# A change to a kernel

A Trainium2 kernel in raw Bass. Each change is traced through the code before it is run; then its result is given, and at the end why.

## The inputs

From the reference program:

~~~python
D_MODEL = 1024
BATCH = 1
SEQ = 256
DEPTH = 2
ATT_HEAD_DIM = D_MODEL // 16
FOX_HEADS = 4
MLSTM_HEADS = 4
MLSTM_HEAD_DIM = D_MODEL // 8
MOBA_HEADS = 4
FOX_W = FOX_HEADS * ATT_HEAD_DIM
MLSTM_W = MLSTM_HEADS * MLSTM_HEAD_DIM
MOBA_W = MOBA_HEADS * ATT_HEAD_DIM
MIX_W = FOX_W + MLSTM_W + MOBA_W
IN_SPLITS = [FOX_W, FOX_W, FOX_W, FOX_HEADS,
             MLSTM_W, MLSTM_W, MLSTM_W, MLSTM_HEADS, MLSTM_HEADS, MLSTM_W,
             MOBA_W, MOBA_W, MOBA_W]
IN_W = sum(IN_SPLITS)
ROPE_DIM = ATT_HEAD_DIM // 4
ROPE_THETA = 500000.0
Q_BLOCK = 128
MLSTM_CHUNK = 128
CONV_WIDTH = 4
MOBA_BLOCK = 256
MOBA_TOPK = 3
N_GROUPS = 4
EXPERTS_PER_GROUP = 8
N_EXPERTS = N_GROUPS * EXPERTS_PER_GROUP
EXPERT_TOPK = 2
D_EXPERT = 512
MOE_BLOCK = 128
ALPHA = (2 * DEPTH) ** 0.25
BETA = (8 * DEPTH) ** -0.25
EPS = 1e-5
kernel_name = 'hymba_fox_mlstm_moba_hmoe_deepnorm'
_drawn_inputs = setup_inputs
def setup_inputs(seed: int = 0) -> dict:
    key = jax.random.key(seed)
    ks = jax.random.split(key, 24)
    nrm = lambda k, shape, scale: jax.random.normal(k, shape, jnp.float32) * scale
    L, D = DEPTH, D_MODEL
    return {
        'x': nrm(ks[0], (BATCH, SEQ, D), 1.0),
        'positions': jnp.broadcast_to(jnp.arange(SEQ, dtype=jnp.int32)[None, :], (BATCH, SEQ)),
        'w_in': nrm(ks[1], (L, D, IN_W), D ** -0.5),
        'b_fox_f': 1.0 + nrm(ks[2], (L, FOX_HEADS), 0.1),
        'b_mlstm_i': nrm(ks[3], (L, MLSTM_HEADS), 0.1),
        'b_mlstm_f': 3.0 + nrm(ks[4], (L, MLSTM_HEADS), 0.5),
        'conv_w': nrm(ks[5], (L, CONV_WIDTH, 2 * MLSTM_W), CONV_WIDTH ** -0.5),
        'g_fox': 1.0 + nrm(ks[6], (L, FOX_W), 0.1),
        'g_mlstm': 1.0 + nrm(ks[7], (L, MLSTM_W), 0.1),
        'g_moba': 1.0 + nrm(ks[8], (L, MOBA_W), 0.1),
        'w_out': nrm(ks[9], (L, MIX_W, D), MIX_W ** -0.5 * BETA),
        'ln1_g': 1.0 + nrm(ks[10], (L, D), 0.1),
        'ln1_b': nrm(ks[11], (L, D), 0.02),
        'w_grp': nrm(ks[12], (L, D, N_GROUPS), D ** -0.5),
        'b_grp': nrm(ks[13], (L, N_GROUPS), 0.01),
        'w_exp_router': nrm(ks[14], (L, D, N_GROUPS, EXPERTS_PER_GROUP), D ** -0.5),
        'b_exp_router': nrm(ks[15], (L, N_GROUPS, EXPERTS_PER_GROUP), 0.01),
        'w_gate': nrm(ks[16], (L, N_EXPERTS, D, D_EXPERT), D ** -0.5),
        'w_up': nrm(ks[17], (L, N_EXPERTS, D, D_EXPERT), D ** -0.5),
        'w_down': nrm(ks[18], (L, N_EXPERTS, D_EXPERT, D), D_EXPERT ** -0.5 * BETA),
        'ln2_g': 1.0 + nrm(ks[19], (L, D), 0.1),
        'ln2_b': nrm(ks[20], (L, D), 0.02),
    }
def setup_inputs(seed=0):
    import zlib
    import numpy as np
    out = dict(_drawn_inputs(seed))
    spreads = {}
    factors = {'b_fox_f': 3.953, 'b_mlstm_i': 64.0, 'b_grp': 39.542, 'b_exp_router': 15.067}
    for name, (base, spread) in spreads.items():
        noise = np.random.default_rng([zlib.crc32(name.encode()), seed]).standard_normal(out[name].shape)
        drawn = base * np.exp(spread * noise) if base else spread * noise
        out[name] = jnp.asarray(drawn.astype(out[name].dtype))
    for name, factor in factors.items():
        out[name] = (out[name] * factor).astype(out[name].dtype)
    return out
~~~

## The kernel

This version passes the check below. Parts that the changes do not touch are left out, as marked.

~~~python
from contextlib import ExitStack
import math
import concourse.bass as bass
from concourse import mybir
ALU = mybir.AluOpType
ACT = mybir.ActivationFunctionType
F32 = mybir.dt.float32
BF16 = mybir.dt.bfloat16
I32 = mybir.dt.int32
AXX = mybir.AxisListType.X
P = 128
SEQ, D, DEPTH = 256, 1024, 2
TT = SEQ // P
KT = D // P
FH, FD = 4, 64
MH, MD = 4, 128
CONV = 4
ROPE_HALF = 8
NG, EG, NE, DE = 4, 8, 32, 512
FT = DE // P
SLOTS = 64
EXTRA = 8
WIDE = 2 * SEQ + SLOTS
ALPHA = (2 * DEPTH) ** 0.25
EPS = 1e-5
BIG = 1e30
CH = 512
# ... lines 28 to 30 left out
COLS = [[(0, 512)], [(512, 772), (2308, 2316)], [(2828, 3340)], [(3340, 3596)], [(772, 1284)],
# ... lines 32 to 38 stand in the diff
    def __call__(self, ins):
# ... lines 40 to 59 left out
def mixer_order():
# ... lines 61 to 64 left out
    for c in range(8):
# ... lines 66 to 71 left out
        if c == 5:
            for tap in range(CONV - 1, -1, -1):
# ... lines 74 to 80 left out
def build(nc, A, out):
    ctx = ExitStack()
    with ctx:
        def sb(name, shape, dt=F32):
            return ctx.enter_context(nc.sbuf_tensor(name, shape, dt))
        def sem(name):
            return ctx.enter_context(nc.semaphore(name))
        ring = sb("ring", [P, 8, KT * CH])
        x = sb("xres", [P, TT, D])
        arena = sb("arena", [P, 5120])
        bufa = arena[:, 0:2048]
        bufe = arena[:, 2048:3072]
# ... lines 93 to 99 stand in the diff
        Wm = sb("Wm", [P, 3 * P])
        catT = sb("catT", [P, SEQ])
        gpad = sb("gpad", [P, TT, P])
        ident = sb("ident", [P, P])
# ... lines 104 to 107 left out
        alpha_i = sb("alpha_i", [P, P])
        iota_f = sb("iota_f", [P, 2 * SEQ])
# ... lines 110 to 112 left out
        iot8 = sb("iot8", [1, EXTRA * NE])
# ... lines 114 to 120 stand in the diff
        ang = sb("ang", [P, TT, ROPE_HALF])
        kk = sb("kk", [P, TT, ROPE_HALF])
        ang_s = sb("ang_s", [P, TT, ROPE_HALF])
# ... lines 124 to 134 stand in the diff
        z12 = sb("z12", [P, TT, 12])
# ... lines 136 to 151 left out
        g4 = sb("g4", [P, TT, NG])
        e4 = sb("e4", [P, TT, NG])
        d4 = sb("d4", [P, TT, NG])
# ... lines 155 to 178 left out
        tabf = sb("tabf", [1, 48])
# ... lines 180 to 186 stand in the diff
        wrow = bufb[:, 512:1024].rearrange("p (k t) -> p k t", k=2)
# ... lines 188 to 191 left out
        xs = arena[:, 0:KT * WIDE].rearrange("p (k s) -> p k s", k=KT)
        xg = [[piece.rearrange("p (k s) -> p k s", k=KT) for piece in two] for two in
# ... lines 194 to 202 left out
        iota_i = bufc[:, 0:2 * SEQ].bitcast(I32)
        desc_i = bufc[:, 512:512 + NE].bitcast(I32)
        iot8_i = bufc[0:1, 1024:1024 + EXTRA * NE].bitcast(I32)
        w2 = Pm[:, 0, 0:SEQ]
        ps = [ctx.enter_context(nc.psum_tensor(f"ps{i}", [P, 512], F32)) for i in range(8)]
        x_in, pos_in = sem("x_in"), sem("pos_in")
# ... lines 209 to 215 stand in the diff
        trig = sem("trig")
# ... lines 217 to 220 left out
        tr_bank = sem("tr_bank")
        tr_dve, tr_act = sem("tr_dve"), sem("tr_act")
# ... lines 223 to 225 left out
        cw_tr, cw_ready = sem("cw_tr"), sem("cw_ready")
# ... lines 227 to 235 left out
        stats_ready, normed, scaled = sem("stats_ready"), sem("normed"), sem("scaled")
        x_done = [sem(f"x_done{tt}") for tt in range(TT)]
        logits = sem("logits")
# ... lines 239 to 243 left out
        windows_ready, hot_ready, tail_zero = sem("windows_ready"), sem("hot_ready"), sem("tail_zero")
        gathered, xs_dve, xs_act, xg_ready = sem("gathered"), sem("xs_dve"), sem("xs_act"), sem("xg_ready")
        gate_used, up_used, down_used = sem("gate_used"), sem("up_used"), sem("down_used")
# ... lines 247 to 252 left out
        def bc(ap, shape):
            return ap.to_broadcast(shape)
        def slot(s, n=CH):
            return ring[:, s, 0:KT * n].rearrange("p (k n) -> p k n", k=KT)
        @block.sync
        def _(sp):
            with nc.allow_non_contiguous_dma(reason="256 positions"):
                sp.dma_start(pos_i[:, :], A["positions"][0].rearrange("(t p) -> p t", p=P)).then_inc(pos_in, 16)
            sp.dma_start(x[:, :, :], A["x"][0].rearrange("(t p) d -> p t d", p=P)).then_inc(x_in, 16)
# ... lines 262 to 273 stand in the diff
                w = {"gate": "w_gate", "up": "w_up", "down": "w_down"}[part]
                for q in range(2):
                    rows = slice(e[q], e[q] + 1) if isinstance(e[q], int) else bass.ds(e[q], 1)
                    src = A[w][l].rearrange("e (p k) n -> e p (k n)", p=P)[rows]
                    sp.dma_start(ring[:, 2 * u + q, :],
                                 src.rearrange("a p n -> (a p) n")).then_inc(expert_in[u], 16)
            load_chunk(0, 0)
            load_chunk(0, 1)
            sp.wait_ge(par_issued, 1)
            done = 0
            for l in range(DEPTH):
                for c in range(0 if l else 2, 8):
                    if l > 0:
                        used, n = ((gate_used, done), (down_used, done_but_1), (up_used, done), (down_used, done))[c // 2]
                        sp.wait_ge(used, n)
                    load_chunk(l, c)
                for u, (part, e) in enumerate((("gate", (0, 1)), ("up", (0, 1)), ("gate", (2, 3)))):
                    sp.wait_ge(proj, NCHUNK * l + 2 * u + 2)
                    load_pair(l, u, part, e)
                for c in (8, 9):
                    sp.wait_ge(proj, NCHUNK * l + c - 1)
                    load_chunk(l, c)
                sp.wait_ge(proj, NCHUNK * l + 10)
                load_pair(l, 3, "down", (0, 1))
                sp.wait_ge(table_ready, l + 1)
                groups = sp.value_load(tabi[0:1, 40:41], min_val=NE // 8, max_val=(NE + EXTRA) // 8)
                def load_group(r0, count):
                    for i in range(3, 3 + count):
# ... lines 302 to 304 left out
                        e = [sp.value_load(tabi[0:1, bass.ds(2 * r0 + 2 * r + q, 1)], min_val=0, max_val=NE - 1)
                             for q in range(2)]
                        before, freed = load_at(i - 4) if i > 3 else (0, "up")
                        sp.wait_ge({"gate": gate_used, "up": up_used, "down": down_used}[freed], done + r0 + before + 1)
                        load_pair(l, (i + 2) % 4, part, e)
                sp.wait_ge(gate_used, done + 1)
                load_pair(l, 0, "up", (2, 3))
                with sp.Fori(0, groups - 1) as i:
                    load_group(4 * i, 12)
# ... lines 314 to 321 stand in the diff
        def _(pool):
# ... lines 323 to 327 left out
            st(g.memset(ident[:, :], 0.0))
            st(g.affine_select(out=ident[:, :], in_=ident[:, :], compare_op=ALU.not_equal, fill=1.0,
                               base=0, pattern=[[-1, P]], channel_multiplier=1))
            g.tensor_copy(identb[:, :], ident[:, :]).then_inc(ident_ready, 1)
# ... lines 332 to 339 left out
            g.iota(iota_i[:, :], pattern=[[1, 2 * SEQ]], base=0, channel_multiplier=0)
# ... lines 341 to 358 left out
            g.tensor_scalar(alpha_i[:, :], ident[:, :], ALPHA, None, ALU.mult).then_inc(consts_ready, 1)
# ... lines 360 to 369 stand in the diff
                    u = bqk[:, tt, :].rearrange("p (h d) -> p h d", d=FD)
# ... lines 371 to 384 left out
                def pick(r, dynamic, only=range(2)):
                    for q in only:
                        i = bass.ds(2 * dynamic + q, 1) if dynamic is not None else slice(2 * r + q, 2 * r + q + 1)
                        at = pool.value_load(tabw[0:1, i], min_val=0, max_val=2 * SEQ)
                        last = g.tensor_copy(xg[r % 2][q], xs[:, :, bass.ds(at, SLOTS)])
                    last.then_inc(xg_ready, 1)
                def pick_rows():
                    pool.wait_ge(windows_ready, l + 1)
                    pool.wait_ge(tail_zero, l + 1)
                    pool.wait_ge(xs_dve, KT // 2 * (l + 1))
                    pool.wait_ge(xs_act, KT // 2 * (l + 1))
# ... lines 396 to 401 left out
                    done = pool.value_load(tabi[0:1, 41:42], min_val=0, max_val=DEPTH * (NE + EXTRA) // 2)
                    with pool.Fori(0, 2 * groups - 1) as i:
                        r = pool.snap(2 * i + 2)
                        for b in range(2):
                            pool.wait_ge(up_used, done + 2 * i + (b + 1))
# ... lines 407 to 410 left out
                for q in range(2):
# ... lines 412 to 436 stand in the diff
            with act.Fori(0, DEPTH) as l:
# ... lines 438 to 453 stand in the diff
                    if c in (4, 5):
                        return
                    chunk(c)
                    if c == 0:
                        a.activation(kf[:, :, :].rearrange("p c t -> p (c t)"), ps[1][:, :], ACT.Copy).then_inc(read_act, 1)
                    elif c == 1:
                        a.activation(v[:, 1, 0:256], ps[3][:, 0:256], ACT.Copy)
                        a.activation(z12[:, 1, :], ps[3][:, 256:268], ACT.Copy).then_inc(read_act, 1)
                        act.wait_ge(az_ready, l + 1)
                        st(a.activation(ls[:, :, :], az[:, :, :], ACT.Exp))
                        a.activation(az[:, :, :], ls[:, :, :], ACT.Ln, bias=1.0).then_inc(ln_ready, 1)
                    elif c == 2:
# ... lines 466 to 471 stand in the diff
                        a.activation(sg[:, 0, :], ps[2][:, :], ACT.Sigmoid)
                        a.activation(sg[:, 1, :], ps[3][:, :], ACT.Sigmoid).then_inc(read_act, 1)
                def attend(it):
                    if it < HEADS:
                        j, b = it, it % 2
                        act.wait_ge(maxed, HEADS * l + j + 1)
                        if kind(j) == "mlstm":
                            if mlstm_up_to(j) > 1:
                                act.wait_ge(prod_done, MLS * l + mlstm_up_to(j) - 1)
                            a.activation(Wm[:, 0:P], ps[7][:, 0:P], ACT.Exp, bias=nmx[:, j % 4, 0:1])
                            a.activation(em[:, j % 4, :], em[:, j % 4, :], ACT.Exp)
                            a.activation(Wm[:, P:3 * P], ps[7][:, P:3 * P], ACT.Exp, bias=nmx[:, j % 4, 1:2]).then_inc(wexp_done, 1)
                        else:
# ... lines 485 to 488 left out
                            a.activation(Pm[:, b, 0:P], ps[4][:, 0:P], ACT.Exp, bias=nmx[:, j % 4, 0:1],
                                         accum_out=stat[:, j % 4, 0:1])
                            a.activation(Pm[:, b, P:3 * P], ps[4][:, P:3 * P], ACT.Exp, bias=nmx[:, j % 4, 1:2],
                                         accum_out=stat[:, j % 4, 1:2]).then_inc(exp_done, 1)
                    if 1 <= it <= HEADS:
# ... lines 494 to 497 left out
                        a.activation(PT[:, j % 2, :], ps[5][:, 0:3 * P], ACT.Copy).then_inc(pt_ready, 1)
# ... lines 499 to 505 left out
                for what, n, part in mixer_order():
# ... lines 507 to 514 left out
                    elif what == "ropek":
                        act.wait_ge(rope_tr, 2 * l + 2)
                        a.activation(kb[:, :, :].rearrange("p c t -> p (c t)"), ps[7][:, :], ACT.Copy).then_inc(kb_ready, 1)
# ... lines 518 to 521 left out
                                            accum_out=ms[:, tt, j:j + 1])
# ... lines 523 to 537 stand in the diff
                        for half in range(2):
                            last = a.activation(x[:, tt, half * CH:(half + 1) * CH], ps[2 * half + tt][:, :], ACT.Identity,
                                                bias=nmr[:, tt:tt + 1], scale=rstd[:, tt:tt + 1])
                        last.then_inc(normed, 1)
                normalise(0)
# ... lines 543 to 556 stand in the diff
                done = act.value_load(tabi[0:1, 41:42], min_val=0, max_val=DEPTH * (NE + EXTRA) // 2)
                first_pair = act.snap(done + 1)
                act.wait_ge(gate_used, first_pair)
                a.activation(sil, ps[4][:, :], ACT.Silu).then_inc(silued, 1)
                act.wait_ge(rows_ps, 2 * l + 2)
                a.activation(wrow.rearrange("p k t -> p (k t)"), ps[7][:, :], ACT.Copy).then_inc(rows_act, 1)
                with act.Fori(0, pairs - 1) as i:
                    n = act.snap(done + i)
                    act.wait_ge(gate_used, n + 2)
# ... lines 566 to 568 left out
                    a.activation(ym[:, CH:2 * CH], ps[7][:, :], ACT.Copy).then_inc(y_act, 1)
                end = act.snap(done + pairs)
                act.wait_ge(down_used, end)
                a.activation(ym[:, CH:2 * CH], ps[7][:, :], ACT.Copy).then_inc(y_act, 1)
# ... lines 573 to 575 left out
        def _(dve):
# ... lines 577 to 584 stand in the diff
            st(d.tensor_tensor(ang[:, :, :], bc(pos_f[:, :].unsqueeze(2), [P, TT, ROPE_HALF]),
# ... lines 586 to 598 left out
            st(d.tensor_scalar(kk[:, :, :], ang_c[:, :, :], math.pi, -2 * math.pi, ALU.is_gt, ALU.mult))
# ... lines 600 to 617 stand in the diff
                dve.wait_ge(consts_ready, 1)
                def chunk(c):
                    dve.wait_ge(proj, NCHUNK * l + c + 1)
                def conv(q, j):
                    back = CONV - 1 - j
                    if back == 0:
                        chunk(4 + q)
                    for c in range(MH):
                        u = ps[2 * q + c // 2][:, (c % 2) * SEQ:(c % 2 + 1) * SEQ]
                        w = cw[:, j * 8 + 4 * q + c:j * 8 + 4 * q + c + 1]
# ... lines 628 to 630 left out
                        else:
                            last = d.scalar_tensor_tensor(o[:, back:], u[:, 0:SEQ - back], w, o[:, back:],
# ... lines 633 to 653 left out
                def gates():
                    dve.wait_ge(read_dve, 7 * l + 2)
                    dve.wait_ge(read_act, 6 * l + 2)
                    dve.wait_ge(par_in, 16 * PAR_DMAS * (l + 1))
# ... lines 658 to 660 left out
                        last = d.tensor_scalar(az[:, :, h:h + 4], z12[:, :, c:c + 4], 0.0, None, ALU.max)
# ... lines 662 to 668 stand in the diff
                def attend(it):
# ... lines 670 to 687 left out
                    if it >= 2:
# ... lines 689 to 694 left out
                        else:
# ... lines 696 to 704 stand in the diff
                                                   rinv[:, j % 4, tt:tt + 1], None, ALU.mult)
                        last.then_inc(o_read, 1)
                lo, mi, hi = FH * FD, FH * FD + MH * MD, D
# ... lines 708 to 713 left out
                for what, n, part in mixer_order():
# ... lines 715 to 718 left out
                    elif what == "att":
# ... lines 720 to 723 left out
                        elif n == 12:
                            dve.wait_ge(rstd_ready, 6 * l + 1)
                            for tt in range(TT):
                                scale_heads(tt, 0, lo, FD, 0)
                                scale_heads(tt, mi, hi, FD, FH)
# ... lines 729 to 734 left out
                    elif what == "cat":
                        dve.wait_ge(cat_tr, l + 1)
                        d.tensor_copy(catT[:, :], ps[7][:, 0:SEQ]).then_inc(cat_ready, 1)
# ... lines 738 to 743 left out
                for tt in range(TT):
                    d.tensor_tensor(y[:, tt, lo:mi], y[:, tt, lo:mi], sg[:, tt, :], ALU.mult).then_inc(y_gated, 1)
# ... lines 746 to 748 left out
                for tt in range(TT):
# ... lines 750 to 757 stand in the diff
                        ready(tt, half)
                        last = d.bn_stats(bns[:, tt, half, :], ps[2 * half + tt][:, :])
                        if half == 1:
# ... lines 761 to 767 left out
                def mixed(tt, half):
                    if tt == 0:
                        dve.wait_ge(mix_half, 2 * l + half + 1)
                    else:
                        dve.wait_ge(proj, NCHUNK * l + 9 + half)
                layer_norm(0, mixed)
                evac_tr(l, 1)
                dve.wait_ge(logits, l + 1)
                st(d.tensor_tensor(lg[:, :, :], ps[5][:, 0:128].rearrange("p (t n) -> p t n", t=TT)[:, :, 0:36],
                                   bc(rb36[:, :].unsqueeze(1), [P, TT, 36]), ALU.add))
                st(d.tensor_reduce(gmx[:, :, :], lg[:, :, 0:NG], AXX, ALU.max))
                d.tensor_tensor(d4[:, :, :], lg[:, :, 0:NG], bc(gmx[:, :, :], [P, TT, NG]), ALU.subtract).then_inc(gdiff, 1)
                st(d.tensor_tensor(g4[:, :, :], lg[:, :, 0:NG], bc(gmx[:, :, :], [P, TT, NG]), ALU.is_equal))
                st(d.tensor_tensor(g4[:, :, :], g4[:, :, :], bc(desc[:, 0:NG].unsqueeze(1), [P, TT, NG]), ALU.mult))
                st(d.tensor_reduce(r1[:, :, :], g4[:, :, :], AXX, ALU.max))
                st(d.tensor_tensor(g4[:, :, :], g4[:, :, :], bc(r1[:, :, :], [P, TT, NG]), ALU.is_equal))
                st(d.tensor_scalar(g4[:, :, :], g4[:, :, :], -1.0, BIG, ALU.add, ALU.mult))
                for tt in range(TT):
                    last = d.tensor_tensor(emk[:, tt, :].rearrange("p (g e) -> p g e", g=NG),
                                           lg[:, tt, NG:36].rearrange("p (g e) -> p g e", g=NG),
                                           bc(g4[:, tt, :].unsqueeze(2), [P, NG, EG]), ALU.add)
# ... lines 789 to 807 left out
                def by_choice(of):
                    return of.unsqueeze(1).unsqueeze(1).to_broadcast([P, 2, TT, NE])
# ... lines 810 to 824 left out
                                                  ALU.is_equal, ALU.add)
# ... lines 826 to 832 stand in the diff
                    last = d.tensor_tensor(sel[:, k], oh[:, k], bc(starts[:, 0:NE].unsqueeze(1), [P, TT, NE]), ALU.mult)
# ... lines 834 to 869 left out
                d.tensor_scalar(tabw[:, NE:NE + EXTRA], tabx[:, :], 0.0, float(2 * SEQ), ALU.max, ALU.min)
# ... lines 871 to 880 left out
                d.memset(ym[:, 0:CH], 0.0).then_inc(y_dve, 1)
                d.memset(ym[:, CH:2 * CH], 0.0).then_inc(y_act, 1)
# ... lines 883 to 890 left out
                done = dve.value_load(tabi[0:1, 41:42], min_val=0, max_val=DEPTH * (NE + EXTRA) // 2)
                with dve.Fori(0, pairs) as i:
                    n = dve.snap(done + i)
# ... lines 894 to 905 left out
                    d.tensor_copy(ym[:, 0:CH], ps[6][:, :]).then_inc(y_dve, 1)
# ... lines 907 to 917 stand in the diff
            t = nc.tensor
            def keep_warm(bank, n, cols=CH, at=0):
                for _ in range(n):
                    t.matmul(ps[bank][:, at:at + cols], identb[:, :], bc(identb[:, 0:1], [P, cols]), start=True, stop=True)
            def transpose_rows(src, ready, n, idle=0):
                for tt in range(TT):
                    if tt == 1:
                        keep_warm(4, idle, P, P)
# ... lines 926 to 932 stand in the diff
            keep_warm(0, WARM_START)
            pe.wait_ge(x_in, 16)
            with pe.Fori(0, DEPTH) as l:
                def project(c, part):
# ... lines 937 to 943 left out
                    if c in (0, 4, 5):
                        j = part
                        for k in range(KT):
                            last = t.matmul(ps[b0 + j // 2][:, (j % 2) * SEQ:(j % 2 + 1) * SEQ],
                                            w[:, k, j * P:(j + 1) * P], xT[:, k, :], start=(k == 0), stop=(k == KT - 1))
                    else:
                        n = sum(b - a for a, b in COLS[c]) if c < 8 else CH
                        src = xT if c < 8 else yT
                        tt = part // 2
                        for k in range((part % 2) * KT // 2, (part % 2 + 1) * KT // 2):
                            last = t.matmul(ps[b0 + tt][:, 0:n], src[:, k, tt * P:(tt + 1) * P], w[:, k, 0:n],
                                            start=(k == 0 and c < 8), stop=(k == KT - 1))
# ... lines 956 to 962 left out
                pe.wait_ge(tr_act, 6 * l + 2)
# ... lines 964 to 969 left out
                def scores(j):
                    h = j % FH
                    at = slice(FD * (h % 2), FD * (h % 2 + 1))
# ... lines 973 to 1000 left out
                def attend(it):
                    if it < HEADS:
                        scores(it)
                    if 1 <= it <= HEADS:
# ... lines 1005 to 1011 left out
                        for q in range(3):
                            last = t.transpose(ps[5][:, q * P:(q + 1) * P], Pm[:, b, q * P:(q + 1) * P], ident[:, :])
# ... lines 1014 to 1032 left out
                def rope_blocks(o):
                    for c in range(2):
                        for tt in range(TT):
                            last = t.transpose(ps[7][:, c * SEQ + tt * P:c * SEQ + (tt + 1) * P],
                                               bqk[:, tt, o + c * P:o + (c + 1) * P], ident[:, :])
                    last.then_inc(rope_tr, 1)
                for what, n, part in mixer_order():
                    if what == "proj":
# ... lines 1041 to 1047 stand in the diff
                    elif what == "cum":
# ... lines 1049 to 1052 left out
                    elif what == "cat":
                        pe.wait_ge(gpad_ready, l + 1)
                        for tt in range(TT):
                            last = t.transpose(ps[7][:, tt * P:(tt + 1) * P], gpad[:, tt, :], ident[:, :])
# ... lines 1057 to 1060 left out
                        rope_blocks(0)
# ... lines 1062 to 1076 stand in the diff
                for c in (8, 9):
                    for part in range(4):
                        project(c, part)
                transpose_rows(x, normed, 4 * l + 3, WARM_NORM)
# ... lines 1081 to 1092 stand in the diff
                t.matmul(ps[4][0:NE, 0:P], mall[:, 1, :], bc(ones[:, :], [P, P]), start=False, stop=True).then_inc(counts, 1)
# ... lines 1094 to 1096 left out
                pe.wait_ge(cnt_ready, l + 1)
# ... lines 1098 to 1104 stand in the diff
                    if k >= 4:
                        pe.wait_ge((xs_dve, xs_act)[k % 2], KT // 2 * l + k // 2 - 1)
                    for tt in range(TT):
                        last = t.matmul(ps[4 + k % 4][:, :], x[:, tt, k:D:KT], hot[:, tt, :],
                                        start=(tt == 0), stop=(tt == TT - 1))
                    last.then_inc(gathered, 1)
                def combine(last_pair=False):
                    for tt in range(TT):
                        for half in range(2):
                            last = t.matmul(ps[2 * half + tt][:, :], wt[:, tt * P:(tt + 1) * P], ym[:, half * CH:(half + 1) * CH],
# ... lines 1115 to 1121 left out
                def spread(bank, i, rows):
                    for k in range(KT):
                        for q in range(2):
                            last = t.matmul(ps[bank][64 * q:64 * q + 64, :], rows[q][:, k, 0:SLOTS],
                                            slot(2 * (i % 4) + q)[:, k, :], start=(k == 0), stop=(k == KT - 1))
                    return last
                def turn(n):
                    pe.wait_ge(h_ready, n + 1)
                    for f in range(FT):
                        last = t.transpose(ps[5][:, f * P:(f + 1) * P], hid[:, f:DE:FT], ident[:, :])
# ... lines 1132 to 1136 left out
                def down(n, i):
                    pe.wait_ge(hT_ready, n + 1)
                    for f in range(FT):
                        for half in range(2):
                            for q in range(2):
                                w = ring[:, 2 * (i % 4) + q, :].rearrange("p (f n) -> p f n", f=FT)
                                last = t.matmul(ps[6 + half][64 * q:64 * q + 64, :], hT[:, f, 64 * q:64 * q + 64],
                                                w[:, f, half * CH:(half + 1) * CH], start=(f == 0), stop=(f == FT - 1))
                    last.then_inc(down_used, 1)
                def pair(gg, rr):
                    n = pe.snap(4 * gg + rr)
                    i = 2 + 3 * rr
                    rows = xg[(rr + 1) % 2]
# ... lines 1150 to 1152 left out
                    spread(4, i, rows).then_inc(gate_used, 1)
# ... lines 1154 to 1157 left out
                    spread(5, i + 2, rows).then_inc(up_used, 1)
# ... lines 1159 to 1164 left out
                spread(4, 0, first_rows).then_inc(gate_used, 1)
# ... lines 1166 to 1215 left out
~~~

## The check

Each version is built for the chip and then run in the instruction-level simulator with its race detector on. The run must end, and the outputs must be finite and agree with the reference within bounds. A version can fail by a data race, a semaphore race, a deadlock, NaN or inf, wrong values, a read of memory that it has not written, or a refusal by the build. The simulator fills memory that was never written with NaN and refuses most reads of bytes that still belong to an earlier tile.

## Change 1, to the kernel above

~~~diff
--- before.py
+++ after.py
@@ -32,7 +32,8 @@
         [(1284, 1796)], [(1796, 2308)], [(2316, 2828)]]
 DVE_READ = [1, 2, 3, 4, 5, 6, 7, 7]
 ACT_READ = [1, 2, 3, 4, 4, 4, 5, 6]
-PAR_DMAS = 11
+PAR_DMAS = 15
+GCOL, LN1, LN2, PRM = 32, 40, 56, 72
 class Steps:
     def __init__(self, eng, sem, base):
         self.eng, self.sem, self.base, self.n = eng, sem, base, 0
@@ -93,7 +94,6 @@
         bufb = sb("bufb", [P, 2048])
         bufc = sb("bufc", [P, 2048])
         bufd = sb("bufd", [P, 1024])
-        lnp = sb("lnp", [P, 2, D])
         qf, kf, qb, kb = (arena[:, 3072 + 512 * i:3584 + 512 * i].rearrange("p (c t) -> p c t", c=FH // 2)
                           for i in range(4))
         Pm = sb("Pm", [P, 2, 3 * P])
@@ -114,7 +114,7 @@
         pcol_i = sb("pcol_i", [P, 1], I32)
         pcol = sb("pcol", [P, 1])
         ones = sb("ones", [P, 1])
-        gb = sb("gb", [P, 2, KT])
+        ge = sb("ge", [P, 2, KT])
         pos_i = sb("pos_i", [P, TT], I32)
         pos_f = sb("pos_f", [P, TT])
         inv = sb("inv", [P, ROPE_HALF])
@@ -124,11 +124,10 @@
         ang_c = sb("ang_c", [P, TT, ROPE_HALF])
         cos = sb("cos", [P, TT, ROPE_HALF])
         sin = sb("sin", [P, TT, ROPE_HALF])
-        cwr = sb("cwr", [CONV * 8, P])
-        cw = sb("cw", [P, CONV * 8])
+        prm = sb("prm", [PRM, P])
+        cw = sb("cw", [P, PRM])
         bias12 = sb("bias12", [P, 12])
         rb36 = sb("rb36", [P, 36])
-        gcol = sb("gcol", [P, KT])
         wr = sb("wr", [P, KT, NG + NE])
         junk = sb("junk", [P, 4, TT, FD])
         junk_m = bufc[:, 0:1024].rearrange("p (t n) -> p t n", t=TT)
@@ -180,7 +179,8 @@
         tabi = sb("tabi", [1, 48], I32)
         total = sb("total", [1, 1])
         xT = bufa[:, :].rearrange("p (k t) -> p k t", k=KT)
-        y = lnp[:, :, :]
+        y = x[:, :, :]
+        lnp = ring[:, 0, 0:2 * D].rearrange("p (i n) -> p i n", i=2)
         v = bufb[:, :].rearrange("p (t n) -> p t n", t=TT)
         yT = bufb[:, :].rearrange("p (k t) -> p k t", k=KT)
         drow = bufb[:, 0:512].rearrange("p (k t) -> p k t", k=2)
@@ -209,7 +209,7 @@
         chunk_in = [sem(f"chunk_in{c}") for c in range(NCHUNK)]
         expert_in = [sem(f"expert_in{u}") for u in range(4)]
         par_issued = sem("par_issued")
-        par_in, ln_in = sem("par_in"), sem("ln_in")
+        par_in, wr_in, ln_in, ln_unit = sem("par_in"), sem("wr_in"), sem("ln_in"), sem("ln_unit")
         inv_ready, ident_ready = sem("inv_ready"), sem("ident_ready")
         consts_ready = sem("consts_ready")
         angles = sem("angles")
@@ -262,12 +262,12 @@
             def load_chunk(l, c):
                 s = slot(SLOT_OF[c])
                 if c >= 8:
-                    src = A["w_out"][l].rearrange("(p k) n -> p k n", k=KT)[:, :, (c - 8) * CH:(c - 7) * CH]
+                    src = A["w_out"][l].rearrange("(k p) n -> p k n", k=KT)[:, :, (c - 8) * CH:(c - 7) * CH]
                     sp.dma_start(s[:, :, :], src).then_inc(chunk_in[c], 16)
                     return
                 at = 0
                 for a, b in COLS[c]:
-                    src = A["w_in"][l].rearrange("(p k) n -> p k n", k=KT)[:, :, a:b]
+                    src = A["w_in"][l].rearrange("(k p) n -> p k n", k=KT)[:, :, a:b]
                     sp.dma_start(s[:, :, at:at + b - a], src).then_inc(chunk_in[c], 16)
                     at += b - a
             def load_pair(l, u, part, e):
@@ -314,8 +314,11 @@
                 last = sp.value_load(tabi[0:1, 43:44], min_val=NE // 2 - 4, max_val=(NE + EXTRA) // 2 - 4)
                 load_group(last, 7)
                 done_but_1, done = sp.snap(done + last + 3), sp.snap(done + last + 4)
+            sp.wait_ge(gate_used, done)
+            for i, name in enumerate(("ln2_g", "ln2_b")):
+                sp.dma_start(lnp[:, i, :], A[name][DEPTH - 1:DEPTH].to_broadcast([P, D])).then_inc(ln_in, 16)
             for tt in range(TT):
-                sp.wait_ge(x_done[tt], 2 * DEPTH + 1)
+                sp.wait_ge(x_done[tt], 1)
                 sp.dma_start(out[0].rearrange("(t p) d -> t p d", p=P)[tt], x[:, tt, :]).then_inc(out_sem, 16)
             sp.wait_ge(out_sem, 16 * TT)
         @block.gpsimd
@@ -360,10 +363,6 @@
             pool.wait_ge(trig, 2)
             with pool.Fori(0, DEPTH) as l:
                 st = Steps(pool, pool_step, l * POOL_LAYER_STEPS)
-                def shift(n):
-                    pool.wait_ge(scaled, 4 * l + 2 * n + 1)
-                    g.tensor_tensor(x[:, 0, :], x[:, 0, :], lnp[:, 1, :], ALU.add).then_inc(x_done[0], 1)
-                shift(0)
                 pool.wait_ge(read_dve, 7 * l + DVE_READ[2])
                 pool.wait_ge(read_act, 6 * l + ACT_READ[2])
                 for tt in range(TT):
@@ -412,25 +411,25 @@
                     for tt in range(TT):
                         powers(2 + 2 * q + tt, mv[:, tt, 1:2], rstd[:, tt:tt + 1])
                     if q == 0:
-                        shift(1)
-                        pool.wait_ge(logits, l + 1)
+                        pool.wait_ge(gathered, KT * l + 1)
                         pool.sem_inc(pool_held, 1)
                         g.memset(xs[:, :, 2 * SEQ:WIDE], 0.0).then_inc(tail_zero, 1)
                         pick_rows()
                 assert st.n == POOL_LAYER_STEPS, st.n
-            pool.wait_ge(scaled, 4 * DEPTH + 1)
+            pool.wait_ge(scaled, 1)
             g.tensor_tensor(x[:, 0, :], x[:, 0, :], lnp[:, 1, :], ALU.add).then_inc(x_done[0], 1)
         @block.scalar
         def _(act):
             a = nc.scalar
             def evac_tr(l, q):
-                act.wait_ge(ln_in, 128 * l + 64 * q + 64)
+                at = (LN2, LN1)[q]
                 for b in (1, 3):
                     act.wait_ge(tr_bank, 12 * l + 8 * q + b + 1)
                     for k in (2 * b, 2 * b + 1):
                         last = a.activation(xT[:, k, :], ps[4 + b][:, (k % 2) * SEQ:(k % 2 + 1) * SEQ], ACT.Identity,
-                                            bias=gb[:, 1, k:k + 1], scale=gb[:, 0, k:k + 1])
+                                            bias=cw[:, at + KT + k:at + KT + k + 1], scale=cw[:, at + k:at + k + 1])
                     last.then_inc(tr_act, 1)
+            act.wait_ge(ln_unit, 2)
             act.wait_ge(angles, 1)
             a.activation(sin[:, :, :], ang_s[:, :, :], ACT.Sin).then_inc(trig, 1)
             a.activation(cos[:, :, :], ang_c[:, :, :], ACT.Sin).then_inc(trig, 1)
@@ -438,16 +437,21 @@
                 st = Steps(act, act_step, l * ACT_LAYER_STEPS)
                 evac_tr(l, 0)
                 with nc.allow_non_contiguous_dma(reason="small parameters"):
-                    act.dma_start(cwr[:, :], A["conv_w"][bass.ds(l, 1)].rearrange("a j (c p) -> (a j c) p", p=P)).then_inc(par_in, 16)
+                    act.dma_start(prm[0:GCOL, :], A["conv_w"][bass.ds(l, 1)].rearrange("a j (c p) -> (a j c) p", p=P)).then_inc(par_in, 16)
                     for i, n in enumerate(("b_fox_f", "b_mlstm_i", "b_mlstm_f")):
                         act.dma_start(bias12[:, 4 * i:4 * i + 4], A[n][bass.ds(l, 1)].to_broadcast([P, 4])).then_inc(par_in, 16)
-                    for n, lo, hi in (("g_fox", 0, 32), ("g_mlstm", 32, 96), ("g_moba", 96, 128)):
-                        act.dma_start(gcol[lo:hi, :], A[n][bass.ds(l, 1)].rearrange("a (p k) -> (a p) k", k=KT)).then_inc(par_in, 16)
-                    act.dma_start(wr[:, :, 0:NG], A["w_grp"][bass.ds(l, 1)].rearrange("a (p k) g -> (a p) k g", k=KT)).then_inc(par_in, 16)
-                    act.dma_start(wr[:, :, NG:NG + NE], A["w_exp_router"][bass.ds(l, 1)].rearrange("a (p k) g e -> (a p) k (g e)", k=KT)).then_inc(par_in, 16)
+                    for n, lo, hi in (("g_fox", GCOL, GCOL + 2), ("g_mlstm", GCOL + 2, GCOL + 6), ("g_moba", GCOL + 6, LN1),
+                                      ("ln1_g", LN1, LN1 + 8), ("ln1_b", LN1 + 8, LN2), ("ln2_g", LN2, LN2 + 8), ("ln2_b", LN2 + 8, PRM)):
+                        act.dma_start(prm[lo:hi, :], A[n][bass.ds(l, 1)].rearrange("a (k p) -> (a k) p", p=P)).then_inc(par_in, 16)
+                    for i, n in enumerate(("ln1_g", "ln1_b")):
+                        act.dma_start(ge[:, i, :], A[n][bass.ds(l, 1)].rearrange("a (p k) -> (a p) k", k=KT)).then_inc(par_in, 16)
                     act.dma_start(rb36[:, 0:NG], A["b_grp"][bass.ds(l, 1)].to_broadcast([P, NG])).then_inc(par_in, 16)
                     act.dma_start(rb36[:, NG:36], A["b_exp_router"][bass.ds(l, 1)].rearrange("a g e -> a (g e)").to_broadcast([P, NE])).then_inc(par_in, 16)
                 act.sem_inc(par_issued, 1)
+                def router_weights():
+                    with nc.allow_non_contiguous_dma(reason="router weights by rows"):
+                        act.dma_start(wr[:, :, 0:NG], A["w_grp"][bass.ds(l, 1)].rearrange("a (k p) g -> (a p) k g", k=KT)).then_inc(wr_in, 16)
+                        act.dma_start(wr[:, :, NG:NG + NE], A["w_exp_router"][bass.ds(l, 1)].rearrange("a (k p) g e -> (a p) k (g e)", k=KT)).then_inc(wr_in, 16)
                 def chunk(c):
                     act.wait_ge(proj, NCHUNK * l + c + 1)
                 def finished(c):
@@ -466,6 +470,7 @@
                         a.activation(bqk[:, 1, :], ps[1][:, :], ACT.Copy).then_inc(read_act, 1)
                     elif c == 3:
                         a.activation(v[:, 1, 768:1024], ps[3][:, 0:256], ACT.Copy).then_inc(read_act, 1)
+                        router_weights()
                     elif c == 6:
                         a.activation(v[:, 1, 256:768], ps[1][:, :], ACT.Copy).then_inc(read_act, 1)
                     elif c == 7:
@@ -523,15 +528,9 @@
                 last.then_inc(squared, 1)
                 for b in (1, 3):
                     act.wait_ge(tr_bank, 4 + 12 * l + b + 1)
-                    a.activation(yT[:, 2 * b, :], ps[4 + b][:, 0:SEQ], ACT.Copy, scale=gcol[:, 2 * b:2 * b + 1])
+                    a.activation(yT[:, 2 * b, :], ps[4 + b][:, 0:SEQ], ACT.Copy, scale=cw[:, GCOL + 2 * b:GCOL + 2 * b + 1])
                     a.activation(yT[:, 2 * b + 1, :], ps[4 + b][:, SEQ:2 * SEQ], ACT.Copy,
-                                 scale=gcol[:, 2 * b + 1:2 * b + 2]).then_inc(tr_act, 1)
-                act.wait_ge(tr_bank, 4 + 12 * l + 4)
-                def load_ln(names):
-                    for i, name in enumerate(names):
-                        act.dma_start(lnp[:, i, :], A[name][bass.ds(l, 1)].to_broadcast([P, D])).then_inc(ln_in, 16)
-                        act.dma_start(gb[:, i, :], A[name][bass.ds(l, 1)].rearrange("a (p k) -> (a p) k", k=KT)).then_inc(ln_in, 16)
-                load_ln(("ln1_g", "ln1_b"))
+                                 scale=cw[:, GCOL + 2 * b + 1:GCOL + 2 * b + 2]).then_inc(tr_act, 1)
                 def normalise(q):
                     for tt in range(TT):
                         act.wait_ge(stats_ready, 4 * l + 2 * q + tt + 1)
@@ -543,14 +542,12 @@
                 evac_tr(l, 1)
                 act.wait_ge(gdiff, l + 1)
                 a.activation(e4[:, :, :], d4[:, :, :], ACT.Exp).then_inc(gexp, 1)
-                for tt in range(TT):
-                    act.wait_ge(x_done[tt], 2 * l + 2)
-                load_ln(("ln2_g", "ln2_b"))
                 act.wait_ge(vdiff, l + 1)
                 a.activation(ex[:, :, :], dd[:, :, :], ACT.Exp).then_inc(vexp, 1)
                 for k in range(1, KT, 2):
                     act.wait_ge(gathered, KT * l + k + 1)
-                    a.activation(xs[:, k, 0:2 * SEQ], ps[4 + k % 4][:, :], ACT.Copy).then_inc(xs_act, 1)
+                    a.activation(xs[:, k, 0:2 * SEQ], ps[4 + k % 4][:, :], ACT.Identity, bias=ge[:, 1, k:k + 1],
+                                 scale=ge[:, 0, k:k + 1]).then_inc(xs_act, 1)
                 act.wait_ge(table_ready, l + 1)
                 act.sem_inc(act_held, 1)
                 pairs = act.value_load(tabi[0:1, 42:43], min_val=NE // 2, max_val=(NE + EXTRA) // 2)
@@ -577,8 +574,8 @@
             d = nc.vector
             st = Steps(dve, dve_setup, 0)
             for i in range(2):
-                d.memset(lnp[:, i, :], 1.0 - i).then_inc(ln_in, 16)
-                d.memset(gb[:, i, :], 1.0 - i).then_inc(ln_in, 16)
+                d.memset(cw[:, LN2 + KT * i:LN2 + KT * (i + 1)], 1.0 - i).then_inc(ln_unit, 1)
+            dve.wait_ge(ln_unit, 2)
             dve.wait_ge(pos_in, 16)
             dve.wait_ge(inv_ready, 1)
             st(d.tensor_copy(pos_f[:, :], pos_i[:, :]))
@@ -600,18 +597,13 @@
             st(d.tensor_tensor(ang_c[:, :, :], ang_c[:, :, :], kk[:, :, :], ALU.add))
             d.tensor_scalar(ang_c[:, :, :], ang_c[:, :, :], pi, -pi, ALU.min, ALU.max).then_inc(angles, 1)
             def evac_tr(l, q):
-                dve.wait_ge(ln_in, 128 * l + 64 * q + 64)
+                at = (LN2, LN1)[q]
                 for b in (0, 2):
                     dve.wait_ge(tr_bank, 12 * l + 8 * q + b + 1)
                     for k in (2 * b, 2 * b + 1):
                         last = d.tensor_scalar(xT[:, k, :], ps[4 + b][:, (k % 2) * SEQ:(k % 2 + 1) * SEQ],
-                                               gb[:, 0, k:k + 1], gb[:, 1, k:k + 1], ALU.mult, ALU.add)
+                                               cw[:, at + k:at + k + 1], cw[:, at + KT + k:at + KT + k + 1], ALU.mult, ALU.add)
                     last.then_inc(tr_dve, 1)
-                dve.wait_ge(tr_bank, 12 * l + 8 * q + 4)
-                for tt in range(TT):
-                    d.tensor_tensor(x[:, tt, :], x[:, tt, :], lnp[:, 0, :], ALU.mult).then_inc(scaled, 1)
-                dve.wait_ge(scaled, 4 * l + 2 * q + 2)
-                d.tensor_tensor(x[:, 1, :], x[:, 1, :], lnp[:, 1, :], ALU.add).then_inc(x_done[1], 1)
             with dve.Fori(0, DEPTH) as l:
                 st = Steps(dve, dve_step, l * DVE_LAYER_STEPS)
                 evac_tr(l, 0)
@@ -662,7 +654,7 @@
                     st(last)
                     d.tensor_tensor(az[:, :, :], mn[:, :, :], az[:, :, :], ALU.subtract).then_inc(az_ready, 1)
                     dve.wait_ge(cw_tr, l + 1)
-                    d.tensor_copy(cw[:, :], ps[7][:, 384:384 + CONV * 8]).then_inc(cw_ready, 1)
+                    d.tensor_copy(cw[:, :], ps[7][:, 384:384 + PRM]).then_inc(cw_ready, 1)
                     dve.wait_ge(cw_ready, l + 1)
                     dve.wait_ge(ln_ready, l + 1)
                     d.tensor_tensor(ls[:, :, :], mn[:, :, :], az[:, :, :], ALU.subtract).then_inc(ls_ready, 1)
@@ -696,9 +688,6 @@
                             dve.wait_ge(exp_done, SOFT * l + soft_up_to(j))
                             st(d.reciprocal(rinv[:, j % 4, :], stat[:, j % 4, :]))
                         dve.wait_ge(pv_done, HEADS * l + j + 1)
-                        if j == 0:
-                            dve.wait_ge(x_done[0], 2 * l + 1)
-                            dve.wait_ge(x_done[1], 2 * l + 1)
                         w, c = width(j), column(j)
                         for tt in range(TT):
                             last = d.tensor_scalar(y[:, tt, c:c + w], ps[6][:, tt * w:(tt + 1) * w],
@@ -750,8 +739,8 @@
                     scale_heads(tt, lo, mi, MD, 2 * FH).then_inc(y_ready, 1)
                 for b in (0, 2):
                     dve.wait_ge(tr_bank, 4 + 12 * l + b + 1)
-                    d.tensor_scalar(yT[:, 2 * b, :], ps[4 + b][:, 0:SEQ], gcol[:, 2 * b:2 * b + 1], None, ALU.mult)
-                    d.tensor_scalar(yT[:, 2 * b + 1, :], ps[4 + b][:, SEQ:2 * SEQ], gcol[:, 2 * b + 1:2 * b + 2],
+                    d.tensor_scalar(yT[:, 2 * b, :], ps[4 + b][:, 0:SEQ], cw[:, GCOL + 2 * b:GCOL + 2 * b + 1], None, ALU.mult)
+                    d.tensor_scalar(yT[:, 2 * b + 1, :], ps[4 + b][:, SEQ:2 * SEQ], cw[:, GCOL + 2 * b + 1:GCOL + 2 * b + 2],
                                     None, ALU.mult).then_inc(tr_dve, 1)
                 def layer_norm(q, ready):
                     for half, tt in ((0, 0), (0, 1), (1, 0), (1, 1)):
@@ -826,7 +815,8 @@
                 last.then_inc(hot_ready, 1)
                 def rows_in(k):
                     dve.wait_ge(gathered, KT * l + k + 1)
-                    d.tensor_copy(xs[:, k, 0:2 * SEQ], ps[4 + k % 4][:, :]).then_inc(xs_dve, 1)
+                    d.tensor_scalar(xs[:, k, 0:2 * SEQ], ps[4 + k % 4][:, :], ge[:, 0, k:k + 1], ge[:, 1, k:k + 1],
+                                    ALU.mult, ALU.add).then_inc(xs_dve, 1)
                 st(d.tensor_scalar(delta[:, :], starts[:, NE:2 * NE], float(NE - 1), float(SLOTS), ALU.add, ALU.mult))
                 st(d.tensor_tensor(delta[:, :], delta[:, :], base_e[:, :], ALU.subtract))
                 for k in range(2):
@@ -907,11 +897,11 @@
                     assert sp_.n == DVE_PAIR_STEPS, sp_.n
                 layer_norm(1, lambda tt, half: dve.wait_ge(acc_done, 2 * l + tt + 1))
                 assert st.n == DVE_LAYER_STEPS, st.n
-            dve.wait_ge(ln_in, 128 * DEPTH + 64)
+            dve.wait_ge(ln_in, 32)
             for tt in range(TT):
                 dve.wait_ge(normed, 4 * DEPTH + tt + 1)
                 d.tensor_tensor(x[:, tt, :], x[:, tt, :], lnp[:, 0, :], ALU.mult).then_inc(scaled, 1)
-            dve.wait_ge(scaled, 4 * DEPTH + 2)
+            dve.wait_ge(scaled, 2)
             d.tensor_tensor(x[:, 1, :], x[:, 1, :], lnp[:, 1, :], ALU.add).then_inc(x_done[1], 1)
         @block.tensor
         def _(pe):
@@ -926,7 +916,7 @@
                     pe.wait_ge(ready, n + tt)
                     for k in range(KT):
                         last = t.transpose(ps[4 + k // 2][:, (k % 2) * SEQ + tt * P:(k % 2) * SEQ + (tt + 1) * P],
-                                           src[:, tt, k:D:KT], ident[:, :])
+                                           src[:, tt, k * P:(k + 1) * P], ident[:, :])
                         if tt == TT - 1 and k % 2:
                             last.then_inc(tr_bank, 1)
             pe.wait_ge(ident_ready, 1)
@@ -1041,7 +1031,7 @@
                         project(n, part)
                         if (n, part) == (1, 3):
                             pe.wait_ge(par_in, 16 * PAR_DMAS * (l + 1))
-                            t.matmul(ps[7][:, 384:384 + CONV * 8], cwr[:, :], ident[0:CONV * 8, 0:CONV * 8],
+                            t.matmul(ps[7][:, 384:384 + PRM], prm[:, :], ident[0:PRM, 0:PRM],
                                      start=True, stop=True).then_inc(cw_tr, 1)
                     elif what == "att":
                         attend(n)
@@ -1062,15 +1052,14 @@
                     elif what == "ropek":
                         pe.wait_ge(qb_ready, l + 1)
                         rope_blocks(2 * P)
-                def residual(tt, n):
-                    pe.wait_ge(x_done[tt], 2 * l + n)
-                    for half in range(2):
-                        t.matmul(ps[2 * half + tt][:, :], alpha_i[:, :], x[:, tt, half * CH:(half + 1) * CH],
-                                 start=True, stop=False)
+                def residual(tt):
+                    for k in range(KT):
+                        t.matmul(ps[2 * (k // 4) + tt][:, (k % 4) * P:(k % 4 + 1) * P], xT[:, k, tt * P:(tt + 1) * P],
+                                 alpha_i[:, :], start=(k % 4 == 0), stop=False)
                 pe.wait_ge(read_dve, 7 * l + DVE_READ[7])
                 pe.wait_ge(read_act, 6 * l + ACT_READ[7])
-                residual(0, 1)
-                residual(1, 1)
+                residual(0)
+                residual(1)
                 transpose_rows(y, y_ready, 2 * l + 1)
                 pe.wait_ge(tr_dve, 6 * l + 4)
                 pe.wait_ge(tr_act, 6 * l + 4)
@@ -1081,12 +1070,13 @@
                 keep_warm(3, WARM_COPY)
                 pe.wait_ge(tr_dve, 6 * l + 6)
                 pe.wait_ge(tr_act, 6 * l + 6)
+                pe.wait_ge(wr_in, 32 * (l + 1))
                 for tt in range(TT):
                     for k in range(KT):
                         last = t.matmul(ps[5][:, tt * 64:tt * 64 + NG + NE], xT[:, k, tt * P:(tt + 1) * P], wr[:, k, :],
                                         start=(k == 0), stop=(k == KT - 1))
                 last.then_inc(logits, 1)
-                residual(0, 2)
+                residual(0)
                 keep_warm(4, WARM_CHOOSE)
                 pe.wait_ge(masks_ready, l + 1)
                 t.matmul(ps[4][0:NE, 0:P], mall[:, 0, :], bc(ones[:, :], [P, P]), start=True, stop=False)
@@ -1098,7 +1088,7 @@
                 t.matmul(ps[6][:, 0:NE], cnts[:, :], tri65[:, 0:NE], start=True, stop=True).then_inc(starts_ps, 1)
                 pe.wait_ge(novt_ready, l + 1)
                 t.matmul(ps[7][:, 0:2 * NE + 1], novt[:, :], tri65[:, :], start=True, stop=True).then_inc(over_ps, 1)
-                residual(1, 2)
+                residual(1)
                 keep_warm(4, WARM_SLOTS)
                 pe.wait_ge(hot_ready, l + 1)
                 for k in range(KT):
~~~

### Trace

1. Hunks in order.
 - `PAR_DMAS` 11 to 15; offsets `GCOL, LN1, LN2, PRM = 32, 40, 56, 72`.
 - The `lnp` tensor goes; `gb`, `gcol`, `cwr` go; `ge [P,2,8]`, `prm [72,P]`, `cw [P,72]` come.
 - `y` becomes `x`; `lnp` becomes ring slot 0, columns 0:2048.
 - New semaphores `wr_in`, `ln_unit`.
 - `w_in` and `w_out` are loaded as `(k p)`.
 - SP loads `ln2` at the end; `x_done` target becomes 1.
 - Pool: `shift` removed, tail memset waits on `gathered`.
 - ACT: evacuation scales from `cw`; parameter DMAs rewritten; router weights moved; `load_ln` removed; `xs` copies gain scale and bias.
 - DVE: memsets of `cw`, no shift of `x`, `cw` copy of 72 columns, `rows_in` scaled, final counts.
 - PE: contiguous transposes, 72-column parameter matmul on `ps[7]`, residual from `xT`, wait on `wr_in`.

2. Parameter count. Per layer: conv 1, biases 3, seven rows into `prm`, two into `ge`, two into `rb36`: 15. Rows of `prm`: 0:32, 32:34, 34:38, 38:40, 40:48, 48:56, 56:64, 64:72. All 72 are written, and widths 256/128=2, 512/128=4, 2 and 8 agree. PE waits `par_in, 16*PAR_DMAS*(l+1)`, a full count, before reading `prm`. Closed.

3. `t.matmul(ps[7][:, 384:384+PRM], prm[:, :], ident[0:PRM, 0:PRM])`: K=72, M=128, N=72, ending at column 456 of 512. The start flag clears bits, not data. Earlier tenants at layer start are transposes k=6,7, and PE has waited `tr_act, 6*l+2`. Could cumulative sums collide in columns 416:456? Their lines are omitted; DVE copies `cw` before it produces `ls_ready`, which is plainly the input of such sums. No printed conflict.

4. Life of `cw`. DVE memsets columns 56:64 to 1 and 64:72 to 0, and both engines wait `ln_unit` 2. At l=0, q=0, `at=LN2`, so `xT` is plain x. The gates copy then installs layer 0's parameters; q=1 uses LN1. At l=1, q=0, `cw` still holds layer 0's `ln2`, the right norm. Can DVE overwrite it while ACT is still reading at l=1? ACT's reads precede `tr_act`, PE waits 8 of those before projecting, `cw_tr` follows, and DVE waits `cw_tr, l+1`. Ordered. ACT's reads of `GCOL` come after `tr_bank`, itself behind `y_ready` from DVE.

5. Feature order. `xT[:,k,:]` now holds feature k*128+p; `w_in`, `w_out`, `wr` and `gcol` columns all use `(k p)`. The experts remain `(p k)`, and the gather still reads `x[:, tt, k:D:KT]`, feature 8p+k; `ge` is loaded `(p k)`. Matches. Column spans of y are 256, 512, 256, equal to 2, 4, 2 rows of `prm`.

6. Gather: `x` holds the unscaled norm, and `xs = ps*g + b`. The bias also reaches any empty column. The 512 columns equal 256 tokens times 2 choices, so each has one token, and the tail 512:576 is zeroed separately. DVE takes one PSUM tensor input plus two fp32 pointer scalars of one dtype, which the Trainium skill permits; ACT takes pointer bias and scale. DVE waited `par_in` in `gates`; ACT reaches `ge` through `gathered`, behind DVE's work. Next layer's `ge` DMA follows `tr_bank` of that layer, behind all `xs` use.

7. Residual. For k=0, `start=True` writes bank `tt`, columns 0:128; k=1..3 write 128:256, 256:384, 384:512 with start False; k=4 starts bank `2+tt`. Do the later three accumulate stale data? The Trainium skill (PSUM page) says a first matmul clears bits of the whole bank, so the next, on disjoint columns, overwrites and sets. Chunks 8 and 9 then add with `start=(k == 0 and c < 8)` False. The product is alpha times `xT` at columns k*128+n, the right place.

8. Is `xT` alive at both residual sites? The first precedes the `y` transposes and q=1 evacuation, in PE order. The second has `residual(1)` after the routing matmuls. `xs = arena[:, 0:4608]` covers `bufa`, and the tail memset at k=0 hits columns 512:576 inside `xT`. Under the old `logits` wait that would race. The new `pool.wait_ge(gathered, KT*l+1)` comes after a PE gather, and matmuls complete in program order, so both residuals are done. DVE and ACT `xs` writes also wait `gathered`. Other aliases of `bufa`, if there are any, lie in omitted lines.

9. Could the later Pool wait deadlock? The first gather needs `hot_ready` from DVE, and gathers k>=4 need `xs_dve`/`xs_act`, not Pool. `pool_held` is now incremented later and no waiter on it is printed. No printed cycle.

10. `y` as `x`. DVE's first write to `y` follows `pv_done`; PE finished the x transposes before that. ACT's `normalise(0)` overwrites `x` after `stats_ready`, behind projections that follow the y transposes. `normalise(1)` waits statistics behind `acc_done`, after all gathers. At l=1 the pattern repeats. The removed `x_done` waits guarded only the removed shifts and `lnp`.

11. Banks for the second residual: 0 and 2, then 1 and 3. ACT's reads of them ended with `normed`, and `transpose_rows(x, normed, 4*l+3, ...)` waited for both token tiles. Closed.

12. `wr`: two DMAs give 32 per layer; PE waits `32*(l+1)`. Layer 1's load is issued after chunk 3 of layer 1, behind layer 0's logits. `"a (k p) g -> (a p) k g"` merges a unit dimension whose stride is no longer p's stride times 128. With a=1 the address is well defined; whether the builder objects is not shown by any line.

13. Ring slot 0 at the end. With N pairs, N a multiple of 4, loads number 5+12(N/4-1)+7=3N. For N=16 the last item is 47, slot pair 3 (down); the last item on slot pair 0 is 44, by the sequence gate 3p-1 = 44 for p=15. So the last user of ring[0] is the final gate matmul, and `sp.wait_ge(gate_used, done)`, `done` being the new total, covers it. N=20 gives gate at 56, again 0 mod 4.

14. Final norm. Two DMAs make `ln_in` 32, the full count. DVE multiplies each tile, `scaled` 1 then 2; Pool adds tile 0 after 1, DVE adds tile 1 after 2. Each `x_done[tt]` rises once, and SP waits 1. No loop increments remain on either.

15. Forecast: no printed line yields a fault. The riskiest new access is the second residual's read of `xT` beside the tail memset, closed by `pool.wait_ge(gathered, KT * l + 1)`. Remaining doubt sits in possible unseen `bufa` aliases, a possible `pool_held` waiter and the unit-dimension merge. A pass is expected.

Verdict before the run: it passes the check (chance of passing: 82 in 100).

### Result

The version passed the check. It also gave the right result on a Trainium2 chip.

## Why change 1 passed

A near version failed with a data race:

~~~text
RaceCondition: Single-core race (core 0)
WRITE(arena) without proper synchronization with prior op READ(arena) which is PE instruction #493, but this WRITE is only synchronized with PE instructions through #490.
Prior Instruction I-3843 :  PE Matmult out=[dt.float32@ps0_set+256:[[512, 128], [1, 128]]] in=[dt.float32@alpha_i_set:[[128, 128], [1, 128]], dt.float32@arena_set+512:[[5120, 128], [1, 128]]] start_tensor_calc=False stop_tensor_calc=False tile_size=(128, 128) tile_position=(0, 0) 
Current Instruction I-1707 :  PL Memset out=[dt.float32@arena_set+512:[[5120, 128], [576, 8], [1, 64]]] mode=Const constant=0  update:S[tail_zero]++1
~~~

From that version to this one:

~~~diff
--- before.py
+++ after.py
@@ -412,5 +412,5 @@
                         powers(2 + 2 * q + tt, mv[:, tt, 1:2], rstd[:, tt:tt + 1])
                     if q == 0:
-                        pool.wait_ge(logits, l + 1)
+                        pool.wait_ge(gathered, KT * l + 1)
                         pool.sem_inc(pool_held, 1)
                         g.memset(xs[:, :, 2 * SEQ:WIDE], 0.0).then_inc(tail_zero, 1)
~~~

The place most easily broken is `xT` in its new role. `residual(tt)` now reads it, and the second pair of residuals runs after the `logits` increment. `xs` shares the arena, so the Pool tail memset writes columns 512:576, 1088:1152 and 1664:1728 of `xT`'s 0:2048.

The near version kept `pool.wait_ge(logits, l + 1)`. Its message names the pair. PE instruction #493 writes `ps0_set+256` from `arena_set+512`, which fits `residual(0)` at k=2: bank 0, column 2*128, arena offset 2*256. The memset writes `arena_set+512`, ordered only through PE #490, likely the last router matmul.

The passing version waits `gathered, KT * l + 1`. The first gather follows `residual(1)` in PE's program, and its increment sits on its last matmul. The TensorE page of the Trainium skill says matmuls start and complete in program order, so all second residual reads are finished. `residual(1)` also needs this: at k=6 it reads 1664:1792. The DVE and ACT `xs` writes wait on `gathered` too.

The deciding rule is that a write over aliased bytes must be ordered after the last read is complete, as by a wait for an increment on that read or on a later compute instruction of its engine. It comes from the code and the message, with matmul order from the skill.

The trace in hindsight. The forecast was right. Step 8 decided it: it placed the second residuals after `logits`, found the overlap at 512:576, said the old wait would race, and closed it with the `gathered` wait. The near version's message names that very pair. One side remark is too narrow: step 10 says that the removed `x_done` waits guarded only the shifts and `lnp`, but the ones in ACT also stood before the `ln2` loads of `gb`, which is gone too, so nothing follows from it. 

Step 3's remark on the cumulative sums, step 6's one token per column, and step 9's account of `pool_held` rest partly on left-out lines. The simulator pass settles its own side of the open doubts: the build accepts the unit-dimension merge, and no hidden `bufa` alias or `pool_held` cycle failed the run. The chip run also gave the right result.

To carry over. When a change makes a later instruction read a buffer that shares memory with another, check that the writer over those bytes is ordered after the new last read, as by a wait on an increment on that read or on a later compute instruction of its engine, not only on the one that marked the old last read.
